# A change to a kernel

A Trainium2 kernel in raw Bass. Each change is traced through the code before it is run; then its result is given, and at the end why.

## The inputs

From the reference program:

~~~python
D_MODEL = 1024
BATCH = 1
SEQ = 256
DEPTH = 2
HEAD_DIM = 64
GROUP_W = D_MODEL // 4
MIX_W = 4 * GROUP_W
DIFF_HEADS = GROUP_W // HEAD_DIM
DIFF_QK_DIM = HEAD_DIM // 2
CONV_W = GROUP_W
CONV_KERNEL = 31
GMLP_HEADS = GROUP_W // HEAD_DIM
GMLP_W = GROUP_W
CHUNK = 128
FOX_HEADS = GROUP_W // HEAD_DIM
FOX_W = GROUP_W
D_FF = ((8 * D_MODEL // 3 + 127) // 128) * 128
Q_BLOCK = 128
N_MOD = 9
EPS = 1e-6
NEG_INF = -1e30
DIFF_Q0 = 0
DIFF_K0 = DIFF_Q0 + DIFF_HEADS * 2 * DIFF_QK_DIM
DIFF_V0 = DIFF_K0 + DIFF_HEADS * 2 * DIFF_QK_DIM
CONV0 = DIFF_V0 + DIFF_HEADS * HEAD_DIM
GMLP0 = CONV0 + 2 * CONV_W
FOX_Q0 = GMLP0 + 2 * GMLP_W
FOX_K0 = FOX_Q0 + FOX_W
FOX_V0 = FOX_K0 + FOX_W
FOX_F0 = FOX_V0 + FOX_W
IN_COLS = FOX_F0 + FOX_HEADS
DIL_GROUPS = ((128, 1), (512, 4), (2048, 16))
HEADS_PER_DIL_GROUP = 4
N_HEADS_A = HEADS_PER_DIL_GROUP * len(DIL_GROUPS)
N_HEADS_B = 6
N_HEADS_C = 6
N_HEADS = N_HEADS_A + N_HEADS_B + N_HEADS_C
MIX_WIDTH = N_HEADS * HEAD_DIM
def setup_inputs(seed=0):
    out = dict(first_inputs(seed))
    for name, value in second_inputs(seed + 1).items():
        if name != "x":
            out[name + "_2"] = value
    return out
def setup_inputs(seed=0):
    import zlib
    import numpy as np
    out = dict(_drawn_inputs(seed))
    spreads = {}
    factors = {'diff_qk_g': 7.763,
     'diff_out_g': 5.028,
     'conv_b': 7.022,
     'conv_norm_g': 5.49,
     'conv_norm_b': 8.0,
     'gmlp_norm_g': 8.0,
     'gmlp_norm_b': 8.0,
     'gmlp_bs': 3.074,
     'fox_qk_g': 8.0}
    for name, (base, spread) in spreads.items():
        noise = np.random.default_rng([zlib.crc32(name.encode()), seed]).standard_normal(out[name].shape)
        drawn = base * np.exp(spread * noise) if base else spread * noise
        out[name] = jnp.asarray(drawn.astype(out[name].dtype))
    for name, factor in factors.items():
        out[name] = (out[name] * factor).astype(out[name].dtype)
    return out
~~~

## The kernel

This version passes the check below. Parts that the changes do not touch are left out, as marked.

~~~python
from contextlib import ExitStack
import math
import numpy as np
import concourse.bass as bass
from concourse import mybir
F32 = mybir.dt.float32
F32R = mybir.dt.float32r
ALU = mybir.AluOpType
ACT = mybir.ActivationFunctionType
AX = mybir.AxisListType
P = 128
D = 1024
S = 256
L = 2
KT = D // P
# ... lines 16 to 28 left out
R_ADA_B, R_NORM_G, R_CONV_B, R_CONV_G, R_CONV_NB = 0, 72, 96, 98, 100
# ... lines 30 to 33 left out
O_BS = O_WST + 512
# ... lines 35 to 40 left out
    at, parts = {}, []
    def put(name, a):
        at[name] = sum(p.shape[1] for p in parts)
# ... lines 44 to 72 left out
    before = (k < q).astype(np.float32)
    before = np.concatenate([before[:P, :], before[P:, P:]], axis=1)
# ... lines 75 to 95 left out
        self.part, self.layer, self.count = "pre", None, {}
    def layers(self, block):
        for layer in range(L):
# ... lines 99 to 101 left out
        self.layer = None
# ... lines 103 to 109 left out
    def step(self, mark=None, sem=None, by=1):
        s = sem or self.own
        self.count[s.name] = self.count.get(s.name, 0) + by
        if mark:
            self.plan.marks[self.part, mark] = (s.name, self.part, self.count[s.name])
        return by
# ... lines 116 to 120 left out
        return sum(self.old.totals.get((name, q), 0) for q in PARTS[:PARTS.index(part)]) + n
    def at(self, mark=None):
        if mark is None:
            return self._value(self.own.name, self.part, self.count.get(self.own.name, 0))
        if not self.old.marks:
            return 1
        for part in PARTS[PARTS.index(self.part)::-1]:
            if (part, mark) in self.old.marks:
                return self._value(*self.old.marks[part, mark])
        raise KeyError(mark)
    def _chunks(self, phase, n, one, two):
        layer = self.layer or 0
# ... lines 133 to 135 left out
    def freed(self, phase, i, before=False):
# ... lines 137 to 155 left out
assert sum(n for _, n in FF_PARTS) == FT
# ... lines 157 to 175 left out
        layer, c = layer - 1, c + ADA_CHUNKS
# ... lines 177 to 229 left out
def place_heads(heads):
    n = {"two banks": 0, "four banks": 0, "stick banks": 0, "tp": 0, "pb": 0, "ps": 0}
    banks = {"two banks": (2, 3), "four banks": (2, 3, 0, 1), "stick banks": (2, 3, 4, 5), "pb": (4, 5)}
    last = {}
# ... lines 234 to 238 left out
        before = last.get((kind, i))
        last[kind, i] = frees
        return i, before
    for u, h in enumerate(heads):
        h.u, h.pair = u, u // 2
        if h.kind == "stick":
            h.sb = [take("stick banks", 4, f"copied {h.name} 0")]
            h.tp = [take("tp", SLOTS, f"sp {h.name}"), take("tp", SLOTS, f"arg {h.name}")]
# ... lines 247 to 261 left out
def build(nc, dram, out, at, old):
    plan = Plan()
    with ExitStack() as ctx:
# ... lines 265 to 268 left out
        bank = ctx.enter_context(nc.psum_tensor("bank", [P, 8, 512], F32))
        ring = sb("ring", RING, 8, 256)
        w_hi, w_lo = sb("w_hi", 2, 8, 256, dtype=F32R), sb("w_lo", 2, 8, 256, dtype=F32R)
        h = sb("h", KT, S)
        hn, hn_lo = sb("hn", KT, S, dtype=F32R), sb("hn_lo", KT, S, dtype=F32R)
        square, square_sum = sb("square", 2, S), sb("square_sum", S)
# ... lines 275 to 279 left out
        cond = sb("cond", KT)
        norm2 = sb("norm2", 40)
        stat = sb("stat", 4, 16)
        small = sb("small", 64)
        ident_r, unseen = sb("ident_r", P, dtype=F32R), sb("unseen", P, dtype=F32R)
        arena = sb("arena", ARENA)
# ... lines 286 to 289 left out
        def view(start, *dims):
            n = int(np.prod(dims))
            assert start + n <= ARENA
            v = arena[:, start:start + n]
            names = " ".join(f"d{i}" for i in range(len(dims)))
            if len(dims) == 1:
                return v
            return v.rearrange(f"p ({names}) -> p {names}", **{f"d{i}": d for i, d in enumerate(dims[1:], 1)})
        act_tmp = view(ARENA - 1024, 2, 512)
        ada_acc = view(ARENA - 2048, 2, ADA_COLS)
        ada_columns = view(ARENA - 2048, sum(n for _, n in ADA_BATCHES) * 16)
        wfx = view(ARENA - 2048, KT, P)
        par_at = ARENA - 2048 - L * N_PAR
        par_all = view(par_at, L, N_PAR)
        ada = view(0, 2, 8, ADA_COLS)
        first_ada = (view(0, 8, ADA_COLS), view(4096, 8, ADA_COLS), view(12288, 8, ADA_COLS), view(16384, 4, ADA_COLS),
# ... lines 306 to 308 left out
        x_rows, x_squares = view(8192 + 2048, 2, D), view(8192 + 2048, KT, S)
        tile1, turned1 = view(0, SLOTS, SCW), view(SLOTS * SCW, SLOTS, SCW)
        o = 2 * SLOTS * SCW
        place = {}
        for name, dims in (("qd", (8, S)), ("kd", (2, S)), ("vd", (2, S)), ("qf", (4, S)), ("kf", (2, S)),
# ... lines 314 to 316 left out
            place[name] = view(o, *dims)
# ... lines 318 to 320 left out
        rows = view(8192, L, P)
        rows_cw = view(8192 + 256, L, P)
        rows_ws = view(8192 + 512, L, 4, P)
        rows_n2 = view(8192 + 1536, P)
        rows_c = view(8192 + 1664, P)
        q2 = view(0, 24, S)
        k2 = view(6144, 12, S)
        v2 = view(9216, 2, MIXW2)
        gates = view(12288, 24, S)
        o2 = view(18432, KT, S)
        merged = view(9216, KT, S)
        up2 = rounded("up2", 0, 32, 2, S)
        tile2, turned2 = view(20480, SLOTS, SCW), view(20480 + SLOTS * SCW, SLOTS, SCW)
        by_cos = view(20480, 2, S)
        result, result_rows = view(0, KT, S), view(KT * S, 2, D)
        def tab(name, n=P, off=0):
            return const[:, at[name] + off:at[name] + off + n]
        ident, ones = tab("ident"), tab("ones")
        norm_total, norm_rstd = bank[:, 4, 0:S], bank[:, 4, S:2 * S]
        normed = bank[:, 5:7, 0:S]
        eps = tab("eps", 1)
        tensor_done, scalar_done = sem("tensor_done"), sem("scalar_done")
        vector_done, pool_done = sem("vector_done"), sem("pool_done")
        weights_used = sem("weights_used")
        silu_done, relu_done = sem("silu_done"), sem("relu_done")
        parts_done = sem("parts_done")
        weights_rounded, weights_split = sem("weights_rounded"), sem("weights_split")
# ... lines 348 to 353 left out
        params_in, stored = sem("params_in"), sem("stored")
        passed = [sem("tensor_passed"), sem("vector_passed"), sem("sync_passed")]
        def done_by(mark):
            return {"turned": tensor_done, "arg": tensor_done, "out": tensor_done, "copied": scalar_done,
                    "max": vector_done, "sp": vector_done, "neg": vector_done}[mark.split()[0]]
        block = ctx.enter_context(nc.Block())
        assert L == 2
        n_rows = [0]
        n_rows_total = L * (4 + 1 + 5 + 1 + 1) + 3
        n_params = [0]
        n_params_total = 2 + L * (1 + 4 + 2 + 1 + 1)
        first_table = at["mix_seen"] + P
        @block.sync
        def _(sp):
            eng = Engine(sp, weights_used, plan, old)
            sp.dma_start(x_rows,
                         dram["x"][0].rearrange("(t p) d -> p t d", p=P)).then_inc(x_in, 16)
            def ada_source(layer, c, k0=0, nk=KT):
                return dram["ada_w"][layer, k0 * P:(k0 + nk) * P, c * ADA_COLS:(c + 1) * ADA_COLS] \
                    .rearrange("(k p) n -> p k n", p=P)
            def ada_fill(layer, c):
                n = ada_sums(layer, c)
                if (layer, c) == (0, ADA_FIRST + 1):
                    sp.wait_ge(tensor_done, eng.at("first ada 1"))
                else:
                    sp.wait_ge(ada_summed, n - 1)
                sp.sem_inc(passed[2], 1)
                sp.dma_start(ada[:, c % 2], ada_source(layer, c)).then_inc(ada_in[c % 2], 16)
            def load(dst, src):
                sp.dma_start(dst, src).then_inc(rows_in, 16)
                n_rows[0] += 1
            for c in range(2):
                sp.dma_start(first_ada[c], ada_source(0, c)).then_inc(first_ada_in[c], 16)
            for l in range(L):
# ... lines 388 to 403 left out
            sp.dma_start(first_ada[2], ada_source(0, 2)).then_inc(first_ada_in[2], 16)
            def fill(phase, i, nk, *sources):
                s = slot_of(phase, i)
                sp.wait_ge(weights_free[s], eng.freed(phase, i, before=True))
                sp.sem_inc(passed[2], 1)
                k = 0
                for src in sources:
                    n = src.shape[1]
                    assert k + n <= nk
                    sp.dma_start(ring[:, s, k:k + n, :], src).then_inc(weights_in[s], 16)
                    k += n
            def chunk(w, layer, k0, nk, col):
                return w[layer, k0 * P:(k0 + nk) * P, col:col + 256].rearrange("(k p) n -> p k n", p=P)
            def param_loads():
                def load(dst, src):
                    sp.dma_start(dst, src).then_inc(params_in, 16)
# ... lines 420 to 424 left out
                for l in range(L):
# ... lines 426 to 438 left out
                    load(par_all[:, l, O_WF:O_WF + 32].rearrange("p (k h) -> p k h", k=KT),
# ... lines 440 to 443 left out
            for half in range(2):
                sp.dma_start(first_ada[3 + half], ada_source(0, 3, 4 * half, 4)).then_inc(first_ada_in[3 + half], 16)
            def ffn(s, w_in, w_out, layer):
                for p in range(PAIRS):
                    if s == "f1" and layer == 0 and p > 0:
                        next(params, None)
                    for r in range(2):
# ... lines 451 to 453 left out
                        if s == "f1" and layer == 0 and (p, r) == (1, 1):
                            sp.wait_ge(tensor_done, eng.at("first ada row 3"))
# ... lines 456 to 465 left out
            for layer in eng.layers("one"):
                ffn("f1", dram["ffn1_w_in"], dram["ffn1_w_out"], layer)
                for _, chunks, col, _ in Z_UNITS:
                    for j, i in enumerate(chunks):
                        nk = 8 // len(chunks)
                        fill("z", i, nk, chunk(dram["w_in"], layer, nk * j, nk, col))
# ... lines 472 to 474 left out
            for layer in eng.layers("two"):
                for _, chunks, col, _ in Z2_UNITS:
                    for j, i in enumerate(chunks):
                        nk = 8 // len(chunks)
                        fill("z2", i, nk, chunk(dram["w_in_2"], layer, nk * j, nk, col))
                for i in range(4):
                    fill("y", i, 8, chunk(dram["w_out_a_2"], layer, 0, 2, 256 * i),
                         chunk(dram["w_out_b_2"], layer, 0, 3, 256 * i), chunk(dram["w_out_c_2"], layer, 0, 3, 256 * i))
                for i in range(4):
                    fill("wo", i, 8, chunk(dram["w_o_2"], layer, 0, 8, 256 * i))
                for i in range(16):
                    fill("up", i, 8, chunk(dram["w_up_2"], layer, 0, 8, 256 * i))
                for i in range(16):
# ... lines 488 to 497 stand in the diff
            def split(phase, i):
                r, q = slot_of(phase, i), split_slot(phase, i)
                for half, done in enumerate((weights_split, weights_free[r])):
                    k0, n = halves(phase, i)[half]
                    ks = slice(half * 4, half * 4 + n)
                    pool.wait_ge(weights_rounded, eng.split_chunk(phase, i) * 2 + half + 1)
# ... lines 504 to 515 left out
        def _(pe):
            eng = Engine(pe, tensor_done, plan, old)
            mm = pe.matmul
# ... lines 519 to 526 left out
            def terms(out, w, w_lo, x, x_lo, token_major, start, stop):
                for i, (a, b) in enumerate(((w, x), (w, x_lo), (w_lo, x))):
                    if token_major:
                        a, b = b, a
                    last = mm(out, a, b, start=start and i == 0, stop=stop and i == 2)
# ... lines 532 to 537 left out
            def product(phase, chunks, outs, token_major=False, free=(), first=None, part=(0, 1)):
# ... lines 539 to 543 left out
                for i in chunks:
                    q = split_slot(phase, i)
                    for half, (k0, n) in enumerate(halves(phase, i)):
# ... lines 547 to 549 left out
                        for k in range(n if first else 0):
                            kx, kw = k_tiles(phase, i)[0] + k0 + k, half * 4 + k
                            pe.wait_ge(scalar_done, eng.at(f"hi {first} {kx}"))
                            for c in range(2):
                                ws = cols(c)[0]
                                mm(outs[c], w_hi[:, q, kw, ws], hn[:, kx], start=kx == 0 and c == 0, stop=False)
                                mm(outs[c], w_lo[:, q, kw, ws], hn[:, kx], start=False, stop=False)
                            pe.wait_ge(vector_done, eng.at(f"split {first} {kx}"))
                            for c in range(2):
                                last = mm(outs[c], w_hi[:, q, kw, cols(c)[0]], hn_lo[:, kx],
                                          start=False, stop=kx == KT - 1 and c == 1)
                        for c, k in [] if first else [(c, k) for c in range(2) for k in range(n)]:
                            ws, xs = cols(c)
                            kx, kw = k_tiles(phase, i)[0] + k0 + k, half * 4 + k
                            last = terms(outs[c], w_hi[:, q, kw, ws], w_lo[:, q, kw, ws], hn[:, kx, xs],
                                         hn_lo[:, kx, xs], token_major, kx == 0 and c == 0, kx == KT - 1 and c == 1)
                        last.then_inc(weights_used, eng.step(f"used {phase} {i}" if half else
                                                             f"half used {phase} {i}", weights_used))
            def out_product(phase, chunks, x, outs, done, free, last_x):
                total = sum(k_tiles(phase, i)[1] for i in chunks)
# ... lines 570 to 589 left out
            def plain_product(phase, chunks, x, outs, done, parts=((0, KT),), free=()):
                total = sum(n for _, n in parts)
                for i, (k0, nk) in zip(chunks, parts):
                    s = slot_of(phase, i)
                    for c in range(2):
# ... lines 595 to 599 left out
                        for k in range(nk):
                            last = mm(outs[c], ring[:, s, k, c * P:(c + 1) * P], x[:, k0 + k, :],
# ... lines 602 to 606 left out
            def norm_sum(n):
                pe.wait_ge(vector_done, eng.at(f"added {n} 5"))
                mm(norm_total, ones, square_sum[:], start=True, stop=False)
                for k in (6, 7):
                    pe.wait_ge(scalar_done, eng.at(f"square {n} {k}"))
                    last = mm(norm_total, ones, square[:, k % 2], start=False, stop=(k == 7))
                last.then_inc(tensor_done, eng.step(f"sum {n}"))
            def ada_reduce(layer, c):
                n, col = ada_sums(layer, c), ada_column(c)
# ... lines 616 to 639 left out
            pe.wait_ge(scalar_done, eng.at("x squares"))
            for k in range(KT):
                last = mm(norm_total, ones, x_squares[:, k], start=(k == 0), stop=(k == KT - 1))
            last.then_inc(tensor_done, eng.step("sum f1"))
# ... lines 644 to 651 left out
            def ada_turn(c):
                pe.wait_ge(scalar_done, eng.at(f"ada row {c}"))
                col = ada_column(c)
# ... lines 655 to 711 left out
            def turned(hd, q, k, tile):
                if hd.kind == "stick":
                    b, sp_ = bank[:, hd.sb[0][0]], tile[:, hd.tp[1][0], :]
                    pe.wait_ge(vector_done, eng.at(f"sp {hd.name}"))
# ... lines 716 to 755 left out
            for layer in eng.layers("one"):
# ... lines 757 to 773 left out
                def group_sum(name, group, b):
                    pe.wait_ge(scalar_done, eng.at(f"{name} squares"))
                    mm(bank[:, b], tab(group), qs[:, 0 if name in ("dq", "fq", "od") else 1, :],
                       start=True, stop=True).then_inc(tensor_done, eng.step(f"{name} sum"))
# ... lines 778 to 790 left out
                for k in range(KT):
                    for i, x in enumerate((hn, hn_lo)):
                        last = mm(bank[:, 4, 0:S], wfx[:, k, :], x[:, k, :].bitcast(F32),
                                  start=(k == 0 and i == 0), stop=(k == KT - 1 and i == 1))
                last.then_inc(tensor_done, eng.step("forget sum"))
                for i in range(8, 10):
                    z_unit(i)
                pe.wait_ge(vector_done, eng.at("gate normed"))
                pe.wait_ge(scalar_done, eng.at("u"))
                for j in range(4):
                    for c in range(2):
                        last = mm(bank[:, j // 2].rearrange("p (a c s) -> p a c s", a=2, c=2)[:, j % 2, c],
# ... lines 803 to 808 left out
                def between(i, rest):
# ... lines 810 to 813 left out
                    if i == 5:
                        pe.wait_ge(vector_done, eng.at("max d3 1"))
                        for j in range(2):
                            last = mm(bank[:, 0, 0:S], ones, cv[:, j, :], start=(j == 0), stop=(j == 1))
                        last.then_inc(tensor_done, eng.step("conv mean"))
                    if i == 6:
                        pe.wait_ge(scalar_done, eng.at("conv squares"))
                        for j in range(2):
                            last = mm(bank[:, 1, 0:S], ones, cg[:, j, :], start=(j == 0), stop=(j == 1))
# ... lines 823 to 829 left out
                pe.wait_ge(vector_done, eng.at("od normed"))
# ... lines 831 to 835 left out
                norm_sum("f2")
                ffn("f2", layer, AFTER_F2[layer])
            for layer in eng.layers("two"):
                norm_sum(f"z2 {layer}")
# ... lines 840 to 864 left out
                for i in range(4):
# ... lines 866 to 871 left out
                    for br, (_, k0, nk) in enumerate(y_parts):
# ... lines 873 to 875 left out
                        for c in range(2):
                            for k in range(nk):
                                last = mm(b[:, c], ring[:, s, k0 + k, c * P:(c + 1) * P], o2[:, k0 + k, :],
# ... lines 879 to 887 left out
                for i in range(16):
                    b = bank[:, i % 4].rearrange("p (c s) -> p c s", c=2)
                    product("up", (i,), (b[:, 0], b[:, 1]), first=None if i else "up",
                            free=((parts_done, f"up split {i - 4}"),) if i >= 4
                            else () if i else ((vector_done, "h up 4"),))
                    if i == 0:
                        norm_sum("up")
                for g in range(4):
                    out_product("dn", tuple(range(4 * g, 4 * g + 4)), up2,
                                (bank[:, 2 * (g % 2), 0:S], bank[:, 2 * (g % 2) + 1, 0:S]), f"dn out {g}",
# ... lines 898 to 907 stand in the diff
            eng._close()
        @block.scalar
        def _(act):
            eng = Engine(act, scalar_done, plan, old)
            f = act.activation
            def load(dst, src):
                act.dma_start(dst, src).then_inc(tables_in, 16)
            load(const[:, 0:first_table], dram["constants"][:, 0:first_table])
            load(rows_c[0:KT], dram["c"].rearrange("o (k p) -> (o k) p", p=P))
            act.wait_ge(tensor_done, eng.at("c turned"))
            f(cond[:], bank[:, 4, 0:KT], ACT.Silu).then_inc(scalar_done, eng.step("cond"))
            for k in range(4):
                act.wait_ge(tensor_done, eng.at(f"x turned {k}"))
                f(h[:, 2 * k:2 * k + 2, :].rearrange("p k s -> p (k s)"), bank[:, k], ACT.Copy) \
                    .then_inc(scalar_done, eng.step("x" if k == 3 else None))
            for k in range(4):
                if k == 0:
                    act.wait_ge(scalar_done, eng.at())
                f(x_squares[:, 2 * k:2 * k + 2], h[:, 2 * k:2 * k + 2, :], ACT.Square) \
                    .then_inc(scalar_done, eng.step("x squares" if k == 3 else None))
            ahead = [0]
            def round_half(phase, i, half):
# ... lines 930 to 932 left out
                f(w_hi[:, q, half * 4:half * 4 + n], ring[:, r, k0:k0 + n], ACT.Copy).then_inc(weights_rounded, 1)
# ... lines 934 to 944 left out
            def take_squares(n, ks):
                for k in ks:
                    act.wait_ge(vector_done, eng.at(f"h {n} {k}"))
                    if k >= 3:
                        act.wait_ge(vector_done, eng.at(f"added {n} {k - 2}"))
                    f(square[:, k % 2] if k else norm_rstd, h[:, k], ACT.Square) \
                        .then_inc(scalar_done, eng.step(f"square {n} {k}"))
            def norm_root(n, dst=norm_rstd, scale=-0.5):
                act.wait_ge(tensor_done, eng.at(f"sum {n}"))
                f(rstd[:], norm_total, ACT.Ln, bias=eps, scale=1.0 / D).then_inc(scalar_done, eng.step())
                act.wait_ge(scalar_done, eng.at())
                f(dst, rstd[:], ACT.Exp, scale=scale).then_inc(scalar_done, eng.step(f"rstd {n}"))
            def weigh_up(ks, gain_at):
                for k in ks:
# ... lines 959 to 961 left out
                    gain = norm2[:, gain_at + k:gain_at + k + 1]
                    f(normed[:, k % 2], h[:, k], ACT.Identity, scale=gain).then_inc(scalar_done, eng.step())
                    f(hn[:, k, :], h[:, k], ACT.Identity, scale=gain).then_inc(scalar_done, eng.step(f"hi up {k}"))
            def norm(n, phase, shift=None, begun=False, late=()):
                if not begun:
                    norm_root(n)
                for k in range(KT):
                    act.wait_ge(vector_done, eng.at(f"normed k {n} {k}"))
                    if shift is None:
                        i = f(hn[:, k, :], normed[:, k % 2], ACT.Copy)
                    else:
                        i = f(hn[:, k, :], normed[:, k % 2], ACT.Identity, bias=mod[:, shift + k:shift + k + 1])
# ... lines 974 to 989 left out
            def ffn(s, following):
                functions("silu_and_others")
                for p in range(PAIRS):
# ... lines 993 to 1003 left out
                    f(gated[:, 2 * p:2 * p + 2, 0, :], bank[:, 2 * j].rearrange("p (c s) -> p c s", c=2), ACT.Copy) \
# ... lines 1005 to 1010 left out
            def squares(name, b, j, i):
                round_to("z", i + 1)
                act.wait_ge(weights_used, eng.at(f"used z {i}"))
                f(qs[:, j], bank[:, b], ACT.Square).then_inc(scalar_done, eng.step(f"{name} squares"))
            def group_rstd(name, b, j, width, after=None):
                act.wait_ge(tensor_done, eng.at(f"{name} sum"))
                if after:
                    act.wait_ge(vector_done, eng.at(after))
                f(rr[:, j], bank[:, b], ACT.Ln, bias=eps, scale=1.0 / width).then_inc(scalar_done, eng.step())
                act.wait_ge(scalar_done, eng.at())
                f(rr[:, j], rr[:, j], ACT.Exp, scale=-0.5).then_inc(scalar_done, eng.step(f"{name} rstd"))
            def exps(hd, tile):
                st = stat[:, hd.u % 4]
                if hd.kind == "stick":
# ... lines 1025 to 1030 left out
                    f(t, t, ACT.Exp, scale=-1.0).then_inc(scalar_done, eng.step())
                    act.wait_ge(scalar_done, eng.at())
                    f(t, t, ACT.Ln, bias=ones[:, 0:1]).then_inc(scalar_done, eng.step(f"ln {hd.name}"))
                    return
                act.wait_ge(vector_done, eng.at(f"neg {hd.name}"))
                scale = 32 ** -0.5 if hd.kind == "diff" else 1.0
# ... lines 1037 to 1067 left out
            def copy_row(c):
                act.wait_ge(tensor_done, eng.at(f"first ada row {c}"))
                f(ada_row[:, c // 2], bank[0:1, 1, :], ACT.Copy).then_inc(scalar_done, eng.step(f"ada row {c}"))
# ... lines 1071 to 1075 left out
            for layer in eng.layers("one"):
# ... lines 1077 to 1107 left out
                f(small[:, 2:4], small[:, 0:2], ACT.Exp).then_inc(scalar_done, eng.step("lambda exp"))
                act.wait_ge(tensor_done, eng.at("forget sum"))
                fbc = small[:, 8:9]
                f(ft[:, 0, :], bank[:, 4, 0:S], ACT.Abs, bias=fbc).then_inc(scalar_done, eng.step())
                act.wait_ge(scalar_done, eng.at())
                f(ft[:, 0, :], ft[:, 0, :], ACT.Exp, scale=-1.0).then_inc(scalar_done, eng.step())
                act.wait_ge(scalar_done, eng.at())
                f(ft[:, 0, :], ft[:, 0, :], ACT.Ln, bias=ones[:, 0:1]).then_inc(scalar_done, eng.step("forget ln"))
# ... lines 1116 to 1125 left out
                f(small[:, 20:22], small[:, 16:20].rearrange("p (c b) -> p c b", c=2)[:, :, 1], ACT.Ln, bias=eps) \
                    .then_inc(scalar_done, eng.step())
                act.wait_ge(scalar_done, eng.at())
                f(small[:, 20:22], small[:, 20:22], ACT.Exp, scale=-0.5) \
                    .then_inc(scalar_done, eng.step("gate rstd"))
                def between(i):
                    if i == 5:
                        act.wait_ge(vector_done, eng.at("conv centred"))
                        f(cg[:], cd[:], ACT.Square).then_inc(scalar_done, eng.step("conv squares"))
                    if i == 6:
                        act.wait_ge(tensor_done, eng.at("conv var"))
                        f(rstd[:], bank[:, 1, 0:S], ACT.Ln, bias=eps, scale=1.0 / 256) \
                            .then_inc(scalar_done, eng.step())
                        act.wait_ge(scalar_done, eng.at())
                        f(rstd[:], rstd[:], ACT.Exp, scale=-0.5).then_inc(scalar_done, eng.step("conv rstd"))
                    if i == 7:
                        act.wait_ge(vector_done, eng.at("heads d0 1"))
                        f(qs[:, 0], od[:].rearrange("p a s -> p (a s)"), ACT.Square) \
                            .then_inc(scalar_done, eng.step("od squares"))
                    if i == 8:
                        group_rstd("od", 0, 0, 64)
                        functions("silu_and_others")
                        act.wait_ge(vector_done, eng.at("conv normed"))
                        for j in range(2):
                            f(mix[:, 2 + j, :], cd[:, j, :], ACT.Silu,
                              bias=par[:, R_CONV_NB + j:R_CONV_NB + j + 1],
                              scale=par[:, R_CONV_G + j:R_CONV_G + j + 1]) \
# ... lines 1153 to 1162 left out
            for layer in eng.layers("two"):
                squares_and_norm(f"z2 {layer}", "z2")
                ahead[0] = 2
                def copy_out(p):
# ... lines 1167 to 1170 left out
                    if i == 5:
                        for a in range(2):
                            f(q2[:, 4 * i:4 * i + 4, :].rearrange("p (t a) s -> p t a s", a=2)[:, :, a], b, ACT.Identity,
                              scale=tab("in64_eighth", 1, a)).then_inc(scalar_done, eng.step(f"z2 out {i}" if a else None))
# ... lines 1175 to 1181 left out
                    f(dst, b, ACT.Copy).then_inc(scalar_done, eng.step(f"z2 out {i}"))
# ... lines 1183 to 1211 left out
                norm_root("up", rstd[:], -1.0)
                for i in range(16):
# ... lines 1214 to 1220 left out
                        round_chunk("dn", i - 14)
                    act.wait_ge(vector_done, eng.at(f"up squared {i}"))
                    f(up2[:, 2 * i:2 * i + 2, 0, :], bank[:, i % 4].rearrange("p (c s) -> p c s", c=2), ACT.Copy) \
                        .then_inc(relu_done, eng.step(f"up hi {i}", relu_done))
                for i in range(2, 16):
                    round_chunk("dn", i)
# ... lines 1227 to 1238 stand in the diff
        def _(dve):
            eng = Engine(dve, vector_done, plan, old)
            tt, ts, stt = dve.tensor_tensor, dve.tensor_scalar, dve.scalar_tensor_tensor
            def col(t, i):
                return t[:, i:i + 1]
            def partial_sum(n, src, part, dst):
                nk = KT
                ts(part, src[:, 0], col(cond, 0), None, ALU.mult).then_inc(vector_done, eng.step())
                for k in range(1, nk - 1):
                    dve.wait_ge(vector_done, eng.at())
                    stt(part, src[:, k], col(cond, k), part, ALU.mult, ALU.add).then_inc(vector_done, eng.step())
                dve.wait_ge(vector_done, eng.at())
                stt(dst, src[:, nk - 1], col(cond, nk - 1), part, ALU.mult, ALU.add).then_inc(ada_summed, 1)
# ... lines 1252 to 1274 left out
            def add_squares(n, g):
                for k in (2 * g, 2 * g + 1):
                    dve.wait_ge(vector_done, eng.at())
                    dve.wait_ge(scalar_done, eng.at(f"square {n} {k}"))
                    if k:
                        tt(norm_rstd if k < 5 else square_sum[:], square[:, k % 2], norm_rstd, ALU.add) \
                            .then_inc(vector_done, eng.step(f"added {n} {k}"))
# ... lines 1282 to 1285 left out
            for l in range(L):
# ... lines 1287 to 1290 left out
            dve.tensor_copy(norm2[:], bank[:, 5, 384:424]).then_inc(vector_done, eng.step("columns"))
            for l in range(L):
# ... lines 1293 to 1295 left out
                   tab("mix_seen").rearrange("p (o t) -> p o t", o=1).to_broadcast([P, 4, P]), ALU.mult) \
                    .then_inc(vector_done, eng.step(f"mix weights {l}"))
            dve.wait_ge(first_ada_in[2], 16)
            partial_sum(1, first_ada[2], bank[:, 3], ada_acc[:, 1])
            dve.wait_ge(vector_done, eng.at())
            def scale_norm(n, gains, shift=None):
                dve.wait_ge(vector_done, eng.at())
# ... lines 1303 to 1314 stand in the diff
                        else:
                            i = stt(hn_lo[:, k - 1, :], normed[:, (k - 1) % 2], col(mod, shift + k - 1),
                                    hn[:, k - 1, :], ALU.add, ALU.subtract)
                        i.then_inc(vector_done, eng.step(f"split {n} {k - 1}"))
            def gated_scale(dst, scale_at, gain_at):
                return stt(der[:, dst:dst + 8], mod[:, scale_at:scale_at + 8], 1.0,
                           par[:, gain_at:gain_at + 8], ALU.add, ALU.mult)
            def ffn(s, gate_at, layer, following):
# ... lines 1323 to 1338 left out
                ts(der[:, 24:32], mod[:, gate_at:gate_at + 8], 0.5, None, ALU.mult) \
                    .then_inc(vector_done, eng.step())
                dve.wait_ge(vector_done, eng.at())
                for g in range(4):
# ... lines 1343 to 1347 left out
                    for c in range(2):
# ... lines 1349 to 1353 left out
                        stt(h[:, k], bank[:, out_bank(g, c), 0:S], col(der, 24 + k), h[:, k], ALU.mult, ALU.add) \
                            .then_inc(vector_done, eng.step(f"h {following} {k}"))
            def maxima(hd, tile, maps=(0, 1, 2)):
                st = stat[:, hd.u % 4]
                if hd.kind == "stick":
# ... lines 1359 to 1362 left out
                    stt(sp_, bank[:, hd.sb[0][0], 0:SCW], 0.0, t, ALU.max, ALU.add) \
                        .then_inc(vector_done, eng.step(f"sp {hd.name}"))
                    return
                for m, (_, _, _, mask) in enumerate(hd.maps):
# ... lines 1367 to 1370 left out
                    for j, (c0, c1) in enumerate(((0, P), (P, SCW))):
                        dve.tensor_tensor_reduce(
                            out=tile[:, hd.tp[m][0], c0:c1], in0=bank[:, hd.sb[m][0], c0:c1],
                            in1=tab(mask, c1 - c0, c0), scale=1.0, scalar=-3e38, op0=ALU.add, op1=ALU.max,
# ... lines 1375 to 1379 left out
                if hd.kind == "diff":
                    i = ts(st[:, 6:10], st[:, 0:4], -(32 ** -0.5), None, ALU.mult)
                elif len(hd.maps) == 1:
                    i = ts(st[:, 6:8], st[:, 0:2], -1.0, None, ALU.mult)
# ... lines 1384 to 1387 left out
            def scaling(hd, tile):
# ... lines 1389 to 1400 left out
                if hd.kind == "diff":
                    ts(st[:, 12:14], st[:, 12:14], small[:, 4:5], None, ALU.mult).then_inc(vector_done, eng.step())
                    dve.wait_ge(vector_done, eng.at())
                    for j, (c0, c1) in enumerate(((0, P), (P, SCW))):
                        a, b = (tile[:, hd.tp[m][0], c0:c1] for m in range(2))
                        ts(a, a, st[:, 10 + j:11 + j], None, ALU.mult).then_inc(vector_done, eng.step())
                        dve.wait_ge(vector_done, eng.at())
                        stt(a, b, st[:, 12 + j:13 + j], a, ALU.mult, ALU.add) \
                            .then_inc(vector_done, eng.step(f"scaled {hd.name}" if j else None))
                    return
                for m in range(n):
                    for j, (c0, c1) in enumerate(((0, P), (P, SCW))):
                        a = tile[:, hd.tp[m][0], c0:c1]
                        ts(a, a, st[:, r0 + j:r0 + j + 1], None, ALU.mult) \
# ... lines 1415 to 1425 left out
            def conv_taps(n):
                for j in range(tap[0], min(tap[0] + n, CONV_K)):
                    if j:
                        dve.wait_ge(vector_done, eng.at())
                    for i in range(2):
                        w = col(par, O_CW + 2 * j + i)
                        src = yp[:, i, j:j + S]
                        part = bank[:, 7, i * S:(i + 1) * S]
                        if j == 0:
                            ins = ts(part, src, w, col(par, R_CONV_B + i), ALU.mult, ALU.add)
# ... lines 1436 to 1453 left out
            for layer in eng.layers("one"):
# ... lines 1455 to 1466 left out
                ts(der[:, 32:36], tab("in32", 4), col(par, R_DQ), None, ALU.mult).then_inc(vector_done, eng.step())
                ts(der[:, 36:38], tab("in64_eighth", 2), col(par, R_FQ), None, ALU.mult) \
                    .then_inc(vector_done, eng.step())
                ts(der[:, 38:39], col(par, R_DO), lam_init[:, 1:2], None, ALU.mult).then_inc(vector_done, eng.step())
# ... lines 1471 to 1473 left out
                dve.tensor_reduce(small[:, 8:9], small[:, 40:44], AX.X, ALU.add).then_inc(vector_done, eng.step())
# ... lines 1475 to 1511 left out
                tt(small[:, 4:5], small[:, 3:4], small[:, 2:3], ALU.subtract).then_inc(vector_done, eng.step())
                dve.wait_ge(vector_done, eng.at())
                tt(small[:, 4:5], small[:, 4:5], lam_init[:, 0:1], ALU.subtract).then_inc(vector_done, eng.step())
# ... lines 1515 to 1530 left out
                for c in range(2):
                    dve.bn_stats(small[:, 24 + 6 * c:30 + 6 * c], vg[:, c, :]).then_inc(vector_done, eng.step())
# ... lines 1533 to 1543 left out
                for k, op in ((0, ALU.mult), (1, ALU.add)):
                    i = tt(vg[:], vg[:], gain[:, k:k + 1].to_broadcast([P, 2, 256]), op)
                    i.then_inc(vector_done, eng.step("gate normed" if k else None))
                    if not k:
                        dve.wait_ge(vector_done, eng.at())
                for j in range(4):
# ... lines 1550 to 1553 left out
                    bias = par[r, O_BS + (j // 2) * P:O_BS + (j // 2 + 1) * P].rearrange("p (o t) -> p o t", o=1)
                    tt(dst, b, bias.to_broadcast([64, 2, P]), ALU.add).then_inc(vector_done, eng.step())
# ... lines 1556 to 1558 left out
                def between(i):
# ... lines 1560 to 1564 left out
                    if i == 7:
                        dve.wait_ge(scalar_done, eng.at("conv rstd"))
                        for j in range(2):
                            tt(cd[:, j, :], cd[:, j, :], rstd[:], ALU.mult) \
                                .then_inc(vector_done, eng.step("conv normed" if j else None))
                    if i == 9:
                        dve.wait_ge(scalar_done, eng.at("od rstd"))
                        for j in range(2):
                            stt(mix[:, j, :], od[:, j, :], col(der, 38), rr[:, 0, j * S:(j + 1) * S],
                                ALU.mult, ALU.mult).then_inc(vector_done, eng.step("od normed" if j else None))
# ... lines 1575 to 1577 left out
                for i in range(4):
                    if i:
                        add_squares("f2", i - 1)
                    for c in range(2):
# ... lines 1582 to 1586 left out
                        stt(h[:, k, :], bank[:, 2 * (i % 2) + c, 0:S], col(mod, 40 + k), h[:, k, :],
                            ALU.mult, ALU.add).then_inc(vector_done, eng.step(f"h f2 {k}"))
                dve.wait_ge(vector_done, eng.at())
                scale_norm("f2", lambda k: col(der, 16 + k), 48)
                ffn("f2", 64, layer, AFTER_F2[layer])
            for layer in eng.layers("two"):
# ... lines 1593 to 1596 left out
                scale_norm(f"z2 {layer}", lambda k: col(norm2, 8 * layer + k))
                cosb = tab("cos", S).rearrange("p (o s) -> p o s", o=1).to_broadcast([P, 2, S])
                sinb = tab("sin", S).rearrange("p (o s) -> p o s", o=1).to_broadcast([P, 2, S])
                for n, i in enumerate(ROTARY):
# ... lines 1601 to 1612 left out
                    if i < 6:
                        dst = q2[:, 4 * i:4 * i + 4, :].rearrange("p (t a) s -> p t a s", a=2)
                        tt(rot[:, 0:t], rot[:, 0:t], by_cos[:, 0:t], ALU.add).then_inc(vector_done, eng.step())
                        for m in range(2 if half else 0):
                            ts(dst[:, 1, m], src[:, 1], tab("in64_eighth", 1, m), None, ALU.mult) \
                                .then_inc(vector_done, eng.step(f"by cos {i}" if m else None))
                        dve.wait_ge(vector_done, eng.at())
                        for m in range(2):
                            ts(dst[:, 0:t, m], rot[:, 0:t], tab("in64_eighth", 1, m), None, ALU.mult) \
# ... lines 1622 to 1646 left out
                for i in range(4):
# ... lines 1648 to 1657 left out
                    for k in (2 * i, 2 * i + 1):
                        dve.wait_ge(scalar_done, eng.at(f"hi up {k}"))
                        tt(hn_lo[:, k, :], normed[:, k % 2], hn[:, k, :], ALU.subtract) \
# ... lines 1661 to 1675 left out
                for g in range(4):
                    if g:
                        add_squares(AFTER_DN[layer], g - 1)
                    for c in range(2):
                        k = 2 * g + c
                        if c == 0:
                            dve.wait_ge(tensor_done, eng.at(f"dn out {g}"))
                        else:
# ... lines 1684 to 1691 stand in the diff
    import concourse.bacc as bacc
    from concourse.bass_utils import run_bass_kernel_spmd
    table, at = constant_tables()
    arrays = {name: np.ascontiguousarray(inputs[name]) for name in IN_NAMES}
    arrays["constants"] = table
    def program(old):
        nc = bacc.Bacc("TRN2", target_bir_lowering=False, num_devices=1)
        dram = {n: nc.dram_tensor(f"in_{n}", a.shape, mybir.dt.from_np(a.dtype), kind="ExternalInput").ap()
                for n, a in arrays.items()}
        out = nc.dram_tensor("out_0", (1, S, D), F32, kind="ExternalOutput").ap()
# ... lines 1702 to 1706 left out
~~~

## The check

Each version is built for the chip and then run in the instruction-level simulator with its race detector on. The run must end, and the outputs must be finite and agree with the reference within bounds. A version can fail by a data race, a semaphore race, a deadlock, NaN or inf, wrong values, a read of memory that it has not written, or a refusal by the build. The simulator fills memory that was never written with NaN and refuses most reads of bytes that still belong to an earlier tile. The race detector takes semaphore waits and drains, with what follows from them, as order. Queue order serves between TensorE's matmuls and transposes, except in the row-tile case below; on another engine it does not order a compute instruction's write after an earlier compute instruction's read, whatever the distance. It also counts as data races, when nothing orders them, two engines on one PSUM bank and 32-partition quadrant, reads included; two matmuls from different row tiles of one tiling mode into one bank and quadrant; and two Pool instructions in which different Q7 cores both read or both write the same 16 partitions, the cores being counted from each operand's start partition. A wait on an engine's compute instruction covers its earlier compute instructions. Most reads of SBUF or PSUM bytes last written under another tensor's name are refused, padding included.

## Change 1, to the kernel above

~~~diff
--- before.py
+++ after.py
@@ -488,10 +488,11 @@
                     k0, nk = DN_PARTS[i % 4]
                     fill("dn", i, nk, chunk(dram["w_down_2"], layer, k0, nk, 256 * (i // 4)))
             for t in range(2):
-                sp.wait_ge(scalar_done, eng.at(f"result {t}"))
-                sp.dma_start(out[0, t * P:(t + 1) * P, :],
-                             result_rows[:, t]).then_inc(stored, 16)
-            sp.wait_ge(stored, 32)
+                for j in range(2):
+                    sp.wait_ge(scalar_done, eng.at(f"result {t} {j}"))
+                    sp.dma_start(out[0, t * P:(t + 1) * P, 512 * j:512 * (j + 1)],
+                                 result_rows[:, t, 512 * j:512 * (j + 1)]).then_inc(stored, 16)
+            sp.wait_ge(stored, 64)
         @block.gpsimd
         def _(pool):
             eng = Engine(pool, pool_done, plan, old)
@@ -898,10 +899,24 @@
                                 ((vector_done, f"h {AFTER_DN[layer]} {2 * g - 4}"), (vector_done, f"h {AFTER_DN[layer]} {2 * g - 3}"))
                                 if g >= 2 else ((parts_done, "up split 13"),) if g == 0 else (),
                                 "up split 15" if g == 0 else None)
-            norm_sum("final")
+            def token_sum(squares, stop):
+                for t in range(2):
+                    last = mm(bank[:, 4, t:t + 1], squares[:, t * P:(t + 1) * P], ones[:, 0:1],
+                              start=squares is first_six and t == 0, stop=stop and t == 1, skip_group_check=True)
+                return last
+            first_six = square_sum
+            pe.wait_ge(vector_done, eng.at("added final 5"))
+            token_sum(first_six, False)
             for t in range(2):
+                if t:
+                    pe.wait_ge(vector_done, eng.at("h final 7"))
                 for k in range(KT):
-                    pe.wait_ge(vector_done, eng.at(f"normed k final {k}"))
+                    if (t, k) == (0, 2):
+                        for j in (6, 7):
+                            pe.wait_ge(scalar_done, eng.at(f"square final {j}"))
+                            last = token_sum(square[:, j % 2], j == 7)
+                        last.then_inc(tensor_done, eng.step("sum final"))
+                    pe.wait_ge(vector_done, eng.at(f"weighted {k}"))
                     b = 2 * t + k // 4
                     turn(bank[:, b, (k % 4) * P:(k % 4 + 1) * P], result[:, k, t * P:(t + 1) * P],
                          f"result turned {t} {k // 4}" if k % 4 == 3 else None)
@@ -1227,12 +1242,18 @@
                     if i in (5, 9, 13):
                         take_squares(AFTER_DN[layer], (i // 2 - 2, i // 2 - 1))
             take_squares("final", (6, 7))
-            norm_root("final")
+            roots = small[:, 48:50]
+            act.wait_ge(tensor_done, eng.at("sum final"))
+            f(roots, bank[:, 4, 0:2], ACT.Ln, bias=eps, scale=1.0 / D).then_inc(scalar_done, eng.step())
+            act.wait_ge(scalar_done, eng.at())
+            f(roots, roots, ACT.Exp, scale=-0.5).then_inc(scalar_done, eng.step())
+            act.wait_ge(scalar_done, eng.at())
             for t in range(2):
                 for j in range(2):
                     act.wait_ge(tensor_done, eng.at(f"result turned {t} {j}"))
                     f(result_rows[:, t, 512 * j:512 * (j + 1)],
-                      bank[:, 2 * t + j], ACT.Copy).then_inc(scalar_done, eng.step(f"result {t}" if j else None))
+                      bank[:, 2 * t + j], ACT.Identity, scale=roots[:, t:t + 1]) \
+                        .then_inc(scalar_done, eng.step(f"result {t} {j}"))
             eng._close()
         assert n_params[0] == n_params_total and n_rows[0] == n_rows_total, (n_params, n_rows)
         @block.vector
@@ -1303,12 +1324,12 @@
                 dve.wait_ge(scalar_done, eng.at(f"rstd {n}"))
                 for k in range(KT + 1):
                     if k < KT:
-                        if k >= 2 and n != "final":
+                        if k >= 2:
                             dve.wait_ge(vector_done, eng.at())
-                        stt(result[:, k] if n == "final" else normed[:, k % 2], h[:, k, :], gains(k), norm_rstd,
+                        stt(normed[:, k % 2], h[:, k, :], gains(k), norm_rstd,
                             ALU.mult, ALU.mult) \
                             .then_inc(vector_done, eng.step(f"normed k {n} {k}"))
-                    if k and n != "final":
+                    if k:
                         dve.wait_ge(scalar_done, eng.at(f"hi {n} {k - 1}"))
                         if shift is None:
                             i = tt(hn_lo[:, k - 1, :], normed[:, (k - 1) % 2], hn[:, k - 1, :], ALU.subtract)
@@ -1684,8 +1705,10 @@
                             dve.wait_ge(weights_used, eng.at(f"used dn {4 * g + 3}"))
                         tt(h[:, k], bank[:, 2 * (g % 2) + c, 0:S], h[:, k], ALU.add) \
                             .then_inc(vector_done, eng.step(f"h {AFTER_DN[layer]} {k}"))
-            dve.wait_ge(vector_done, eng.at())
-            scale_norm("final", lambda k: col(norm2, 32 + k))
+                        if layer + 1 == L:
+                            dve.wait_ge(vector_done, eng.at())
+                            ts(result[:, k], h[:, k], col(norm2, 32 + k), None, ALU.mult) \
+                                .then_inc(vector_done, eng.step(f"weighted {k}"))
             eng._close()
     return plan
 def kernel(**inputs):
~~~

### Trace

1. The hunks in order.
- Sync: the output store is split into four DMAs of [128, 512], each waiting on `result {t} {j}`. The final wait becomes `stored` 64.
- Tensor: `norm_sum("final")` becomes `token_sum`, N=1 matmuls into `bank[:, 4, 0:2]`. The turns into banks 0 to 3 wait on `weighted {k}`.
- Scalar: the root is taken on `small[:, 48:50]` from bank 4, and the copies out gain `scale=roots[:, t:t + 1]`.
- Vector `scale_norm`: the "final" special cases go.
- Vector dn loop: for the last layer, each k now writes `result[:, k]` from `h[:, k]`, marked `weighted {k}`. The closing `scale_norm("final", ...)` goes.

2. Store counts: 2 x 2 DMAs at 16 each give 64, matching `sp.wait_ge(stored, 64)`. The Scalar engine marks each of the four `result {t} {j}`, and each DMA reads exactly the 512 columns that its mark covers. This is consistent.

3. Do the `token_sum` shapes and flags hold? The stationary operand is `squares[:, t*P:(t+1)*P]`, with K=128 and M=128. The moving operand is `ones[:, 0:1]`, so the output is [128, 1], a token's sum over the 128 partitions.
- `start` is true only for `square_sum` with t=0. By the Trainium skill's PSUM accumulation rules, this clears the bits of all of bank 4 in the written quadrants.
- t=1 with `start=False` then finds a clear bit in column 1 and overwrites. The calls for j=6 and 7 accumulate in both columns.
- `squares is first_six` is false for the slices of `square`, so no second clear occurs.
The sums are right.

4. Bank 4 also holds `norm_rstd`, the accumulator for squares 0 to 4. The last user is the k=5 add, which reads `norm_rstd` and writes `square_sum`. The Tensor engine waits on `added final 5`, which follows that read. Squares 6 and 7 go to `square[:, 0]` and `square[:, 1]`. The Scalar engine reads bank 4 after `sum final`, while later turns touch banks 0 to 3. No conflict appears in bank 4.

5. Do the turns overwrite dn outputs still being read? For t=0 they write banks 0 and 1. Those were last read by `h final 4` and `h final 5` (g=2). In DVE order `add_squares(..., 2)`, which makes `added final 5`, comes at g=3 after both, and the Tensor engine has waited for it. For t=1 they write banks 2 and 3, read by `h final 6` and `h final 7`; the added wait on `h final 7` closes that.

6. Roots: `small` has 64 columns, so 48:50 is in bounds. The Ln writes both columns before the Exp, and waits separate Ln, Exp and the scaled copies. Tokens lie on partitions after the turn, so scale [P, 1] for t is the right per-token factor. `bank[:, 2*t + j]` follows `result turned {t} {j}`.

7. The moved writes: which bytes is `result`? The line is `result, result_rows = view(0, KT, S), view(KT * S, 2, D)`. Thus `result` is arena words 0 to 2047, and `result[:, 0]` is words 0 to 255. The other tenant is `up2 = rounded("up2", 0, 32, 2, S)`, start 0 with 32 x 2 x 256 = 16384 words. The body of `rounded` is left out; its arguments have the form of name, start and dims. On that reading `up2[:, kk]` spans words 512*kk to 512*kk+511, so the eight `result` tiles cover `up2[:, 0:4]`.

8. When is `up2` last read? `out_product("dn", tuple(range(4*g, 4*g + 4)), up2, ...)` runs for g=0 to 3. Sync fills chunk i with `k0, nk = DN_PARTS[i % 4]` and columns `256 * (i // 4)`. Each group therefore makes 256 output features over the full contraction, including kk 0 to 3. Chunks of groups 1, 2 and 3 all still read `up2[:, 0:4]`.

9. Before the change, `result` was written only in `scale_norm("final")`, after `rstd final`, after `sum final`, which the Tensor engine issued behind all four dn products. That chain ordered every `up2` read before the first `result` write. The removed call takes it away.

10. First trip now, g=0, c=0, k=0. DVE waits on `dn out 0`, adds bank 0 into `h[:, 0]`, waits for itself, then runs `ts(result[:, k], h[:, k], ...)` into words 0 to 255, which are `up2[:, 0, 0]`. The Tensor engine goes on to group 1, whose free tuple is `()`. Its matmuls read those words for features 256 to 511. Is any edge available between write and read? The DVE write waits on group 0's completion only, and `h final 0` is required by the Tensor engine only at g=2. For rounding, the Scalar engine's `take_squares` for k 0 and 1 stands at i=5, too late to order group 1's first chunk. No printed line orders the pair.

11. Middle trip: g=2 waits on `h final 1`. That increment follows `weighted 0`, so group 2 surely reads a weighted result tile in place of the high part of `up2` tile 0. This would be wrong data, or a read of bytes last written under arena's name. Last trip, g=3: `dn out 3` comes after nearly all reads, so k=6 is probably harmless.

12. `result_rows` at words 2048 to 4095 is written by the Scalar engine after the turns, behind every dn product, so it adds nothing.

13. Weighing. The norm algebra, bank 4, banks 0 to 3, the roots and the split store all hold. The fault is the early write of `result` over live `up2`. The first pair met is DVE `result[:, 0]` against the group 1 matmul reads, unordered on every schedule, so a data race is the expected report. The refusal for a foreign name on the same bytes is the nearest alternative, with wrong values behind both.

Verdict before the run: it fails with a data race (chance of passing: 4 in 100).

### Result

The version failed with a data race.

~~~text
RaceCondition: Single-core race (core 0)
WRITE(arena) without proper synchronization with prior op READ(up2_50) which is PE instruction #13748, but this WRITE is only synchronized with PE instructions through #13735.
Prior Instruction I-17509 :  PE Matmult wait:S[weights_split]>=293 out=[dt.float32@bank_set+1024:[[4096, 128], [1, 256]]] in=[dt.float32r@up2_50_set:[[16384, 128], [1, 256]], dt.float32r@w_hi_set:[[4096, 128], [1, 128]]] start_tensor_calc=True stop_tensor_calc=False tile_size=(128, 128) tile_position=(0, 0) 
Current Instruction I-24316 : DVE TensorScalarPtr wait:S[vector_done]>=1469 out=[dt.float32@arena_set:[[25088, 128], [1, 256]]] in=[dt.float32@h_set:[[2048, 128], [1, 256]], dt.float32@norm2_set+32:[[40, 128], [1, 1]]] op0=AluOpType.mult reverse0=False op1=AluOpType.bypass reverse1=False apply_transpose=False is_tensor_scalar_addr=False is_scalar_tensor_tensor=False is_tensor_tensor_scan=False negate_second_output=False  update:S[vector_done]++1
~~~

## Trying a fix

Step 10 found this: DVE I-24316 is `ts(result[:, k], ...)` for k=0, at `arena` offset 0. PE #13748 (I-17509) reads `up2_50` in a later dn product, while DVE is synchronized only through #13735. `result` needs words outside `up2`; the dead `o2` range, 18432 to 20479, fits it exactly.

~~~diff
--- before.py
+++ after.py
@@ -333,5 +333,5 @@
         tile2, turned2 = view(20480, SLOTS, SCW), view(20480 + SLOTS * SCW, SLOTS, SCW)
         by_cos = view(20480, 2, S)
-        result, result_rows = view(0, KT, S), view(KT * S, 2, D)
+        result, result_rows = view(18432, KT, S), view(KT * S, 2, D)
         def tab(name, n=P, off=0):
             return const[:, at[name] + off:at[name] + off + n]
~~~

`result` now starts above the 16384 words of `up2` and ends where `tile2` begins. The last reads of `o2` are the y products, which the wait on `dn out 0` covers. `result_rows` stays over `up2`, written only after the turns. The risks are a left-out tenant of that range still live during dn, and a fault in the new token sums or store that the first race hid; both look small. Chance of passing: 87 in 100.

The patched version passed the check.

The run reports no unordered access to words 18432 to 20479, and the new token sum, roots and four stores pass with it; the patched version was not run on a chip. The patch cures the fault and gives up no part of the change. That `o2` is dead during dn was partly a guess at left-out lines. `view(16384, KT, S)`, just past `up2`, is another place that the printed sizes allow.

## Why change 1 failed

The rule comes from the check: on another engine than the reader's, a write needs a path of waits or drains from every earlier reader of its bytes. Before the change, `rstd final` supplied it, through `sum final` behind all dn products.

A chip would be harmed. The Trainium skill calls the engines unsynchronized, and group 2, which waits for `h final 1`, must read words that `weighted 0` has already replaced.

The trace in hindsight. Steps 7 to 10 decided it, and the message bears out step 10's pair: DVE's k=0 write against a group 1 read. Step 7 rested on the left-out body of `rounded`; the message supports it, since `up2_50_set` is read at offset 0 with a row of 16384 words and clashes with `arena` offset 0. Step 10 is loose in one point: it takes `dn out 0` for the completion of group 0, but the Vector engine's code waits on `used dn 3` for c=1. The message fits a mark on the c=0 output alone, since DVE is ordered only through #13735 and the read that starts bank 2 is #13748. This leaves the fault unchanged, as neither wait covers group 1.

Step 11's "probably harmless" for k=6 rests on the left-out `out_product` and was not run alone. The passing run raises no objection to what steps 2 to 6 accept: `token_sum`, the roots and the four stores. The patched version no longer overlaps `result` with `up2`, while `result_rows` still does, behind the turns, as step 12 says.

To carry over. When a write is moved ahead of a reduction whose wait used to stand before it, list every buffer that aliases its destination and find that buffer's last reader. A wait on one output group does not cover later groups that read the same operand again.
